# A change to a kernel

A Trainium2 kernel in Tile. Each change is traced through the code before it is run; then its result is given, and at the end why.

## The inputs

From the reference program:

~~~python
D_MODEL = 1024
BATCH = 1
SEQ = 256
DEPTH = 1
DEC_BATCH = 8
DEC_SEQ = 4
PAST_LEN = 2048
PAGE_SIZE = 128
D_CONV = D_MODEL // 2
CONV_WIDTH = 31
D_SSM = D_MODEL // 2
SSM_GROUP = 16
SSM_GROUPS = D_SSM // SSM_GROUP
SSM_STATE = 64
N_EXPERTS = 32
TOP_K = 4
D_FF = D_MODEL
SWIGLU_LIMIT = 7.0
SWIGLU_ALPHA = 1.702
DT_MIN = 1e-3
DT_MAX = 1e-1
LN_EPS = 1e-5
DN_ALPHA = (2 * DEPTH) ** 0.25
DN_BETA = (8 * DEPTH) ** -0.25
IN_COLS = 2 * D_CONV + D_SSM + 2 * D_MODEL
kernel_name = "gated_conv_s5_moe_decoder_step"
_first_inputs = setup_inputs
_narrow_inputs = setup_inputs
~~~

The reference program's inputs, by name, type and shape:

~~~text
x_prompt: float32 [1, 256, 1024]
x_sample: float32 [8, 4, 1024]
state_conv: float32 [1, 8, 30, 512]
state_ssm_re: float32 [1, 8, 32, 64]
state_ssm_im: float32 [1, 8, 32, 64]
c_prompt: float32 [1, 1024]
c_sample: float32 [8, 1024]
w_ada: float32 [1, 1024, 6144]
b_ada: float32 [1, 6144]
w_in: float32 [1, 1024, 3584]
b_in: float32 [1, 3584]
w_dw: float32 [1, 31, 512]
b_dw: float32 [1, 512]
conv_ln_g: float32 [1, 512]
conv_ln_b: float32 [1, 512]
w_pw: float32 [1, 512, 1024]
b_pw: float32 [1, 1024]
lam_re: float32 [1, 32, 64]
lam_im: float32 [1, 32, 64]
log_dt: float32 [1, 32]
b_re: float32 [1, 32, 64, 16]
b_im: float32 [1, 32, 64, 16]
c_re: float32 [1, 32, 16, 64]
c_im: float32 [1, 32, 16, 64]
d_skip: float32 [1, 32, 16]
w_sv: float32 [1, 512, 1024]
b_sv: float32 [1, 1024]
w_sg: float32 [1, 512, 1024]
b_sg: float32 [1, 1024]
w_out: float32 [1, 1024, 1024]
b_out: float32 [1, 1024]
ln1_g: float32 [1, 1024]
ln1_b: float32 [1, 1024]
w_router: float32 [1, 1024, 32]
b_router: float32 [1, 32]
w1: float32 [1, 32, 1024, 2048]
b1: float32 [1, 32, 2048]
w2: float32 [1, 32, 1024, 1024]
b2: float32 [1, 32, 1024]
ln2_g: float32 [1, 1024]
ln2_b: float32 [1, 1024]
~~~

## The kernel

This version passes the check below. Parts that the changes do not touch are left out, as marked.

~~~python
import concourse.bass as bass
from concourse import mybir
F32 = mybir.dt.float32
I32 = mybir.dt.int32
U32 = mybir.dt.uint32
BF16 = mybir.dt.bfloat16
F32R = mybir.dt.float32r
AF = mybir.ActivationFunctionType
ALU = mybir.AluOpType
PSUM = bass.MemoryType.PSUM
P = 128
LEAD, KEEP = 2, 4
ON = {"B00": "V", "B01": "V", "B20": "V", "B21": "V", "B31": "V", "C10": "V", "C11": "V", "C20": "V", "C21": "V", "C30":
      "V", "C31": "V", "C40": "V", "C41": "V", "H2": "G", "L11": "V", "M0": "G", "M1": "G", "M2": "G", "R00": "V", "R01": "G",
      "R11": "G", "R21": "G", "R31": "G", "T00": "V", "T01": "A", "T02": "V", "T03": "A", "T10": "V", "T11": "A", "T20": "V",
      "T21": "A", "T30": "V", "T32": "V", "U01": "A", "U02": "V", "U03": "V", "U11": "A", "U12": "V", "U22": "V", "U23": "V",
      "U30": "G", "U32": "V", "W0": "V", "W2": "V", "W4": "V", "a0": "G", "a2": "G", "b01": "V", "b02": "V", "b03": "V", "b11":
      "V", "b20": "V", "b21": "V", "b22": "V", "b23": "V", "b30": "G", "b32": "G", "b33": "V", "g2": "G", "l2": "G", "l5": "G",
      "l6": "G", "m5": "V", "m7": "V", "n31": "G", "n33": "G", "n51": "G", "o0": "V", "o2": "V", "o3": "V", "o6": "V", "o7": "V",
      "p2": "G", "p6": "G", "pw4": "V", "q10": "G", "q11": "G", "q12": "G", "q15": "G", "q2": "G", "q5": "G", "q9": "G", "s1":
      "G", "sg2": "G", "sv0": "G", "x0": "V", "x1": "V", "x2": "V", "x3": "V", "y00": "A", "y10": "A", "y12": "A", "y21": "V",
      "y22": "A", "y31": "V", "z0": "V", "z1": "V", "z2": "V", "z3": "V", "z4": "V", "z6": "V"}
ORDER = """C3 w0 C2 C0 W0 C1 s0 s1 w1 W1 s2 w2 W2 s3 U0 g0 U1 U3 U2 w3 m t C4 a0 D3 W3 S0 r m D1 S1 S2 L0 D1 R0 L1 R1 m m g1 R2 a1 T m
# ... lines 24 to 27 left out
MED = {"hh0": 0, "mg0": 0, "hh1": 1, "mg1": 1, "cb": 2, "mgh0": 2, "cs": 3, "mgh1": 3, "bb": 4, "H0": 4, "ge": 4, "sq": 4,
       "vh": 4, "xsq0": 4, "H1": 5, "yh": 5, "xa0": 5, "zs": 6, "rs": 6, "xa1": 6, "U": 7, "sv2": 7,
       "xsq1": 7, "b1m": 2, "v": 8, "hm0": 8, "scr": 7, "r4": 9, "yx": 9, "hm1": 9}
SBUF = 212 * 1024 - 4352
MAGIC = 12582912.0
TWO_PI = 6.283185
ALPHA = 2.0 ** 0.25
EPS = 1e-5
ENG = mybir.EngineType
NE = 32
NB = 9
TAIL = 0
NONE = 512
class Mem:
    def __init__(self, nc, size):
        nc.alloc_sbuf_tensor("sbuf", (P, size // 4), F32, side="right")
        self.nc, self.base, self.size, self.n = nc, nc.sbuf_top, size, 0
    def at(self, off, shape, dt, name):
        self.n += 1
        return self.nc.alloc_sbuf_tensor_at(f"{name}.{self.n}", list(shape), dt, offset=self.base + off)[:]
class Region:
    def __init__(self, mem, lo, hi):
        self.mem, self.lo, self.hi, self.tags = mem, lo, hi, {}
    def take(self, size):
        o = self.lo
        self.lo += -(-size // 32) * 32
        assert self.lo <= self.hi, (self.lo, self.hi)
        return o
    def reserve(self, tag, size, bufs=1):
        if tag not in self.tags:
            self.tags[tag] = [self.take(size) for _ in range(bufs)]
        return self.tags[tag]
    def tile(self, shape, dt, name, tag=None, bufs=1):
        size = 2 if dt == BF16 else 4
        for n in shape[1:]:
            size *= n
        o = self.reserve(tag or name, size, bufs)
        o.append(o.pop(0))
        return self.mem.at(o[-1], shape, dt, name)
class Slots:
    def __init__(self, mem, offs, words):
        self.mem, self.ready, self.words, self.held = mem, list(offs), words, {}
    def get(self, name, at=0):
        assert self.ready and name not in self.held, (name, list(self.held))
        self.held[name] = self.ready.pop(self.ready.index(at) if at else 0)
        return self.view(name, name)
    def view(self, name, new, lo=0, n=None):
        return self.mem.at(self.held[name] + 4 * lo, (P, n or self.words), F32, new)
    def free(self, *names):
        self.ready += [self.held.pop(n) for n in names]
def front(tc, A, O, cst, wr, mo, ms, fp, pm, hp, hl, h2, h2d, cm, posm, cnt, modd, rsc, b1h):
# ... lines 79 to 82 left out
    def psum(name, bufs=4, tag="mm"):
        return pm.tile([P, 512], F32, tag=tag, bufs=bufs, name=name)
    def tr(name):
        return psum(name, 3, "tr")
    def small(shape, name, dt=F32, r=fp):
        return r.tile(shape, dt, name)
    o = fp.take(2240)
    early, late = (Region(fp.mem, o, o + 2240) for _ in range(2))
    def med(name, shape=(4, 288), low=None):
        n = 1
        for d in shape:
            n *= d
        t = (ms.view(name, low) if low else ms.get(name, mo[MED[name]]))[:, 0:n]
        if len(shape) == 2:
            return t.rearrange("p (a b) -> p a b", a=shape[0])
        return t.rearrange("p (a b c) -> p a b c", a=shape[0], b=shape[1])
    def part(name, new, i, n):
        return ms.view(name, f"{new}{i}", 288 * n * i, 288 * n).rearrange("p (a b) -> p a b", a=n)
    def h512(name):
        return fp.tile([P, 512], F32, tag="sg", bufs=2, name=name)
    def split(x, hi, lo, e=nc.vector):
        nc.scalar.copy(hi.bitcast(F32R), x)
        e.tensor_tensor(lo.bitcast(F32R), x, hi, op=ALU.subtract)
    def on(key, least="V"):
        return {"V": V, "G": g, "A": nc.scalar}[ON.get(key, least)]
    def cp(key, out, in_, least="A"):
        e = on(key, least)
        (e.copy if e is nc.scalar else e.tensor_copy)(out, in_)
    def wsplit(name, x, half, k, e):
        hi = fp.tile([P, 1024], F32, tag="hi", bufs=3, name=f"{name}h{half}")
        lo = wr.view(name, f"{name}l{half}", 1024 * half, 1024)
        split(x[:, 1024 * half:1024 * half + 1024], hi, lo, e)
        return [y.rearrange("p (k n) -> p k n", k=k) for y in (hi, lo)]
    def mm3(out, w, x, ks=None, late=False):
        n = len(w)
        for k in ks or range(n):
            (wh, wl), (xh, xl) = ([a.bitcast(F32R) for a in p] for p in (w[k], x[k]))
            nc.tensor.matmul(out, wh, xh, start=k == 0, stop=False)
            nc.tensor.matmul(out, wh, xl, start=False, stop=False)
            if not late:
                nc.tensor.matmul(out, wl, xh, start=False, stop=k == n - 1)
        for k in range(n) if late else ():
            nc.tensor.matmul(out, w[k][1].bitcast(F32R), x[k][0].bitcast(F32R), start=False, stop=k == n - 1)
    def tp(out, in_):
        n = in_.shape[0]
        nc.tensor.transpose(out, in_, ident[0:n, 0:n])
    q = nc.scalar
    g = nc.gpsimd
    V = nc.vector
# ... lines 132 to 135 left out
    def load_ada0(k):
        wada.append(slot(f"wada0_{k}"))
        nc.sync.dma_start(wada[k], A["w_ada"][0, k * P:(k + 1) * P, 0:2048])
# ... lines 139 to 159 left out
    def vcol(n, j):
        return vt[:, off[n] + j:off[n] + j + 1]
    def vcols(n, k=8):
        return vt[:, off[n]:off[n] + k]
# ... lines 164 to 170 left out
    def mod_k(ps, k, w):
        for c in range(4):
            nc.tensor.matmul(ps[32 * c:32 * c + 32, :], cT[:, k, :], w[:, c * 512:c * 512 + 512],
                             start=k == 0, stop=k == 7, tile_position=(0, 32 * c))
    def mod_end(gi, m):
        pt = tr(f"tm{gi}")
        for i in range(4):
            tp(pt[:, i * P:i * P + P], m[:, i * P:i * P + P])
        o = small([P, 16, 9], f"md{gi}")
        tt(o.rearrange("p (c i) s -> p c i s", c=4), pt.rearrange("p (i c s) -> p c i s", i=4, c=4)[:, :, :, 0:9],
           vt[:, 16 * gi:16 * gi + 16].rearrange("p (c i) -> p c i", c=4).unsqueeze(3).to_broadcast([P, 4, 4, 9]), op=ALU.add)
        return o
# ... lines 183 to 199 left out
    def frac(x, tmp):
        V.tensor_scalar(tmp, x, MAGIC, None, op0=ALU.add)
        V.tensor_scalar(tmp, tmp, MAGIC, None, op0=ALU.subtract)
        tt(x, x, tmp, op=ALU.subtract)
# ... lines 204 to 237 left out
    def bc16(x):
        return x.unsqueeze(2).to_broadcast([P, 16, 16])
# ... lines 240 to 245 left out
    Q = [slot("Qre").rearrange("p (a s c) -> p a s c", a=16, s=4),
# ... lines 247 to 257 left out
    G = ((slice(0, 64), slice(0, 16)), (slice(64, 128), slice(16, 32)))
# ... lines 259 to 280 left out
    H = [med(f"H{i}", (16, 73)) for i in range(2)]
# ... lines 282 to 284 left out
    W = [slot(f"W{i}").rearrange("p (a q) -> p a q", a=16) for i in range(2)]
    def w_tr(n, ps):
        i, j = n // 4, n % 4
        for a in range(4):
            tp(ps[:, a * P:a * P + P], Q[i][:, 4 * j + a].rearrange("p s c -> p (s c)"))
        return n, ps
    def w_out(n, ps):
        i, j = n // 4, n % 4
        cp(f"W{n}", W[i][:, 4 * j:4 * j + 4], ps.rearrange("p (a q) -> p a q", a=4))
# ... lines 294 to 315 left out
    def weights():
        for nm in ORDER:
# ... lines 318 to 323 left out
            elif s == "q":
                yield nm, "w_in", 6 + j // 2, j % 2, 8
            elif s == "o" and j % 2 == 0:
                for n in ("sg", "sv"):
                    yield f"{n}{j}", f"w_{n}", j // 4, j // 2 % 2, 4
            elif s == "p" and j in (0, 2, 4, 6):
                yield f"pw{j}", "w_pw", j // 4, j // 2 % 2, 4
        for j in range(8):
            yield f"o{j}", "w_out", j // 2, j % 2, 8
    loads, nw, seen, md_n = [], 0, set(), 0
    for nm in ORDER:
        if nm == "m" and md_n % 9 < 8:
            loads.append((nw, 1, "w_ada", 8 + md_n // 9 * 8 + md_n % 9))
        md_n += nm == "m"
# ... lines 338 to 340 left out
    for i, (nm, n, b, *_) in enumerate(halves):
        if (n, b) not in seen:
            seen.add((n, b))
            loads.append((i - LEAD, 0, n, b))
# ... lines 345 to 347 left out
    def pump(n=None, b=None):
        while loads and (len(wr.ready) > KEEP or n and (n, b) not in loaded):
            m, i = loads.pop(0)
            t = loaded[m, i] = slot(f"{m}{i}")
            nc.sync.dma_start(t, A[m][i] if m != "w_ada" else A[m][0, i % 8 * P:(i % 8 + 1) * P, i // 8 * 2048:(i // 8 + 1) * 2048])
        return loaded.get((n, b))
    ws, todo, half = {}, iter(halves), {}
    def ahead(n=1):
        for _ in range(n):
            x = next(todo, None)
            if x:
                nm, n_, b, h, k = x
                ws[nm] = wsplit(f"{n_}{b}", pump(n_, b), h, k, on(nm, "G" if nm[0] in "po" else "V")) + [f"{n_}{b}"]
    def used(j):
        n = ws.pop(j)[2]
        half[n] = half.get(n, 0) + 1
        if half[n] == 2:
            wr.free(n)
# ... lines 366 to 369 left out
    for k in range(10):
        if k < 8:
# ... lines 372 to 375 left out
            else:
                e.tensor_scalar(x, x, md0[:, 8 + k, 0:1], md0[:, k, 0:1], op0=ALU.mult, op1=ALU.add)
        if k % 2 and k > 2:
            n = (k - 3) // 2
            split(hp[n], hh[n // 2][:, n % 2 * 2:n % 2 * 2 + 2], hl[n], on(f"M{n}"))
# ... lines 381 to 396 left out
    def proj(nm, x=hx, ps=None, ks=None):
        ps = ps or psum(f"z{nm}")
        h, l, _ = ws[nm]
        mm3(ps[:, 0:288], [(h[:, k], l[:, k]) for k in range(8)], x, ks, nm == "s0")
        if not ks or 7 in ks:
            used(nm)
        return ps[:, 0:288]
    ahead(3)
    cb = med("cb", (4, 286))
    cs = med("cs", (4, 8, 34))
# ... lines 407 to 412 left out
    U = med("U", (16, 72))
    X = {}
    def st_s(j):
        ps = proj(f"s{j}")
        nc.scalar.activation(zs[:, j], ps, AF.Identity, bias=vcol("b_in", 8 + j))
        ahead()
    def st_w(n):
        X[f"w{n}"] = [w_tr(i, tr(f"tW{i}")) for i in (2 * n, 2 * n + 1)]
    def st_W(n):
        for x in X[f"w{n}"]:
            w_out(*x)
        if n == 3:
            wr.free("Qre", "Qim")
    def st_C(k):
        make_cl(k)
        if k == 4:
            wr.free("pb")
            ms.free("s4a", "s4b")
    def st_U(r):
        for s in range(4):
            o = U.rearrange("p (j r) n -> p r j n", r=4)[32 * s:32 * s + 32, r]
            i_ = zs.rearrange("p j (n s) -> p s j n", s=4)[32 * r:32 * r + 32, s]
            cp(f"U{r}{s}", o, i_, "G" if s % 2 else "A")
    def st_g(j):
        pg = proj(f"g{j}")
        X["sg"] = h512(f"sgl{j}")[:, 0:288]
        nc.scalar.activation(X["sg"], pg, AF.Sigmoid, bias=vcol("b_in", 4 + j))
        ahead()
    def st_a(j):
        pa, sg = proj(f"a{j}"), X["sg"]
        V.scalar_tensor_tensor(cb[:, j, 30:286], pa[:, 0:256], vcol("b_in", j), sg[:, 0:256], op0=ALU.add, op1=ALU.mult)
        V.scalar_tensor_tensor(cs[:, j, :, 30:34], pa[:, 256:288].rearrange("p (s i) -> p s i", i=4), vcol("b_in", j),
                               sg[:, 256:288].rearrange("p (s i) -> p s i", i=4), op0=ALU.add, op1=ALU.mult)
        ahead()
    def st_e(_):
        g.dma_start(O["conv_s"], cs[:, :, :, 4:34])
        g.dma_start(O["conv_p"], cb[:, :, 256:286])
    v = []
    def vt_(j):
        if not v:
            v.append(med("v"))
        return v[0][:, j, 0:256] if isinstance(j, int) else v[0][:, j, 0:256]
    def conv2(j):
        V.tensor_scalar(vt_(j), cb[:, j, 0:256], wd[:, 0, j:j + 1], vcol("b_dw", j), op0=ALU.mult, op1=ALU.add)
        yield
        for k in range(1, 31):
            V.scalar_tensor_tensor(vt_(j), cb[:, j, k:k + 256], wd[:, k, j:j + 1], vt_(j), op0=ALU.mult, op1=ALU.add)
            yield
    def conv1(j, n):
        for k in range(31):
            t = fp.tile([P, n, 256], F32, tag="tap", bufs=2, name=f"tap{k}") if k else vt_(slice(j, j + n))
            for i in range(n):
                nc.scalar.activation(t[:, i], cb[:, j + i, k:k + 256], AF.Identity, scale=wd[:, k, j + i:j + i + 1],
                                     bias=0.0 if k else vcol("b_dw", j + i))
            if k:
                g.tensor_tensor(vt_(slice(j, j + n)), vt_(slice(j, j + n)), t, op=ALU.add)
            yield
    taps = {"D": (x for j in range(2) for x in conv2(j)), "A": conv1(2, 2)}
    def st_D(n):
        for _ in range(n):
            next(taps["D"], None)
    def st_A(n):
        for _ in range(n):
            next(taps["A"], None)
    vs = small([P, 4, 8, 4], "vs")
    def st_x(i):
        w = X[f"x{i}"] = slot(f"win{i}")
        t = w[:, 0:992].rearrange("p (s i k) -> p s i k", s=8, i=4)
        c = cs[:, i]
        c = bass.AP(tensor=c.tensor, offset=c.offset, ap=[c.ap[0], [34, 8], [1, 4], [1, 31]])
        w = wd[:, :, i].unsqueeze(1).unsqueeze(1).to_broadcast([P, 8, 4, 31])
        on(f"x{i}", "G").tensor_tensor(t, c, w, op=ALU.mult)
    def st_X(i):
        t = X[f"x{i}"][:, 0:992].rearrange("p (s i k) -> p s i k", s=8, i=4)
        V.tensor_reduce(vs[:, i], t, axis=mybir.AxisListType.X, op=ALU.add)
        wr.free(f"win{i}")
    gts = {}
    def gt(j):
        j = (j + 8) % 16
        if j // 6 not in gts:
            gts[j // 6] = slot(f"gt{j // 6}")
        return gts[j // 6][:, (j % 6) * 288:(j % 6) * 288 + 288]
    def st_q(j):
        ps = proj(f"q{j}")
        nc.scalar.activation(gt(j), ps, AF.Sigmoid, bias=vcol("b_in", 12 + j))
        ahead()
        X["gates"] = X.get("gates", 0) + 1
        if X["gates"] == 16:
            ms.free("hh0", "hh1")
    def st_m(_):
        next(steps)
    ssm = small([P, 2, 16, 8], "ssm")
    def st_S(n):
# ... lines 506 to 511 left out
        S = []
        for i in range(2):
            ps = psum(f"S{a0}_{i}")
            for a in range(na):
                nc.tensor.matmul(ps[:, a * 72:a * 72 + 72], W[i][:, a0 + a], U[:, a0 + a], start=True, stop=True)
            S.append(ps[:, 0:na * 72].rearrange("p (a n) -> p a n", a=na))
        sl = slice(a0, a0 + na)
# ... lines 519 to 526 left out
    def scan(i):
        wro = X["wro"]
        V.tensor_tensor_scan(wro[:, i * 1024:i * 1024 + 1024], X["r4"], wro[:, i * 1024:i * 1024 + 1024], 0.0, op0=ALU.mult, op1=ALU.add)
    after = (slice(1, 64), slice(0, 63)), (slice(72, 73), slice(63, 64))
    def st_r(_):
        X["r4"] = med("r4", (16, 64)).rearrange("p a n -> p (a n)")
        r4v = X["r4"].rearrange("p (a n) -> p a n", a=16)
        nc.scalar.copy(r4v, mag[:, 3].unsqueeze(2).to_broadcast([P, 16, 64]))
        g.memset(r4v[:, :, 0:1], 0.0)
# ... lines 536 to 572 left out
    def st_L(i):
        clt.append(slot(f"CL{i}").rearrange("p (a k c) -> p a k c", k=4, a=16))
        g.memset(clt[i], 0.0)
        for n, (rr, cc) in enumerate(G):
            cp(f"L{i}{n}", clt[i][rr, :, :, cc], cld[i][rr])
        if i:
            wr.free("CLd")
    def st_t(_):
        X["T"] = slot("T").rearrange("p (a q) -> p a q", a=16)
        g.memset(X["T"], 0.0)
        X["dg"] = h512("dg")[0:32].rearrange("p (a c) -> p a c", a=16)
        tt(X["dg"], ident[0:32, 0:32].unsqueeze(1).to_broadcast([32, 16, 32]), dsk.unsqueeze(2).to_broadcast([32, 16, 32]), op=ALU.mult)
    def st_T(_):
        ps, T, dg = psum("T"), X["T"], X["dg"]
        pv = ps.rearrange("p (j q) -> p j q", j=4)
        for j in range(4):
            for n in range(5):
                for r in range(4):
# ... lines 591 to 594 left out
                    elif n == 2:
                        nc.tensor.matmul(o[:, 0:32], ident[0:32, 0:32], dg[:, a], start=False, stop=True, **pos)
                    else:
                        nc.tensor.matmul(o[:, 32:P], bq[:, n - 3, a], clt[n - 3][:, a, 0:3].rearrange("p k c -> p (k c)"),
# ... lines 599 to 603 left out
    def st_y(r):
# ... lines 605 to 607 left out
        for j in range(4):
            a = 4 * j + r
            nc.tensor.matmul(ps[:, j], X["T"][:, a], U[:, a], start=True, stop=False)
            for i in range(2):
                nc.tensor.matmul(ps[:, j], clt[i][:, a].rearrange("p k c -> p (k c)"), H[i][:, a, 0:72], start=False, stop=i == 1)
# ... lines 613 to 637 left out
    def proj4(nm, j, x):
        h, l, _ = ws[f"{nm}{j - j % 2}"]
        c = slice(j % 2 * P, j % 2 * P + P)
        ps = psum(f"{nm}{j}")
        mm3(ps[:, 0:288], [(h[:, k, c], l[:, k, c]) for k in range(4)], x)
        if j % 2:
            used(f"{nm}{j - 1}")
            ahead()
        return ps[:, 0:288]
    def mg(j):
        return X["mg"][j][:, 0]
# ... lines 649 to 652 left out
    def st_M(_):
        g1c, a2, b2 = md[1][:, 0:8], md[2][:, 0:8], md[1][:, 8:16]
        X.update(g1c=g1c, a2=a2, b2=b2)
        g.tensor_tensor(gb, g1c, vcols("b_out").unsqueeze(2).to_broadcast(b9), op=ALU.mult)
        g.tensor_scalar(a2, a2, 1.0, None, op0=ALU.add)
        g.tensor_tensor(t9, a2, vcols("ln1_b").unsqueeze(2).to_broadcast(b9), op=ALU.mult)
        g.tensor_tensor(b2, b2, t9, op=ALU.add)
        g.tensor_tensor(a2, a2, vcols("ln1_g").unsqueeze(2).to_broadcast(b9), op=ALU.mult)
        g.tensor_scalar(lga[:, 0:8], vcols("ln1_g"), ALPHA, None, op0=ALU.mult)
        g.tensor_scalar(lga[:, 8:16], vcols("ln1_b"), ALPHA, None, op0=ALU.mult)
    def b84(x, h):
        return x[:, 4 * h:4 * h + 4, 1:9].unsqueeze(3).to_broadcast([P, 4, 8, 4])
    def smp(x):
        return x[:, :, 256:288].rearrange("p j (s i) -> p j s i", i=4)
# ... lines 667 to 681 left out
    def st_E(_):
        st_D(100)
        st_A(100)
        fp.tags["hi"].insert(0, min(fp.tags["tap"]))
        ms.free("cb", "cs")
        X["on512"] = small([P, P], "on512", r=late2)
        g.memset(X["on512"], 1.0 / 512.0)
        g.tensor_tensor(v[0][:, :, 256:288].rearrange("p j (s i) -> p j s i", i=4), vs,
                        vcols("b_dw", 4).unsqueeze(2).unsqueeze(3).to_broadcast([P, 4, 8, 4]), op=ALU.add)
# ... lines 691 to 704 left out
    M = (P, P, 32)
    lgt = small([P, 3, 32], "lgt", r=late)
    lgb = small([P, 3, 32], "lgb", r=late)
    def st_i(_):
        wrt = X["wrt"] = small([P, 8, 32], "wrt", r=late2)
        q.dma_start(wrt, A["w_router"][0].rearrange("(k p) e -> p k e", p=P))
        X["brt"] = small([P, 32], "brt", r=late)
        q.dma_start(X["brt"], A["b_router"].to_broadcast([P, 32]))
        X["tri"] = small([P, P], "tri", r=late2)
        q.dma_start(X["tri"], A["params"][:, 480:608])
    def st_I(_):
# ... lines 716 to 723 left out
        X["h2b"] = fp.tile([P, 2, 1024], F32, "h2b", "tab")
# ... lines 725 to 727 left out
    def st_h(i):
        m = M[i + 1]
        for h in range(2):
            ps = psum(f"h2b{i}_{h}")
            for k in range(4):
                nc.tensor.matmul(ps[0:m, k * P:k * P + P], X["bb"][i][:, 4 * h + k], ident, start=True, stop=True)
            nc.scalar.copy(X["h2b"][0:m, i, 512 * h:512 * h + 512], ps[0:m])
        ps = psum(f"lgb{i}")
        for k in range(8):
            nc.tensor.matmul(ps[0:m, 0:32], X["bb"][i][:, k], X["wrt"][:, k], start=k == 0, stop=k == 7)
        for t in (2,) if i else (0, 1):
            tt(lgb[0:m, t], ps[0:m, 0:32], X["brt"][0:m], op=ALU.add)
# ... lines 740 to 777 left out
    def st_k(_):
        ps = tr("g2")
        tp(ps[0:72, 0:P], md[2][:, 8:16].rearrange("p c s -> p (c s)"))
        g2 = h512("g2")[0:72, 0:P]
        nc.scalar.copy(g2, ps[0:72, 0:P])
        nc.sync.dma_start(modd.rearrange("s (c p) -> c s p", c=8), g2)
# ... lines 784 to 814 left out
    def mean_mm(j):
        nc.tensor.matmul(pmu[:, 0:288], on1k, xa[j // 4][:, j % 4], start=j == 0, stop=j == 7)
# ... lines 817 to 820 left out
    for j in range(8):
        ps = first[j][:, 0:288] if j < 3 else proj(f"o{j}", mp)
        ahead()
        xj = xa[j // 4][:, j % 4]
        V.scalar_tensor_tensor(xj[:, 0:256], ps[:, 0:256], g1c[:, j, 0:1], xj[:, 0:256], op0=ALU.mult, op1=ALU.add)
        ts = late.tile([P, 8, 4], F32, tag="ts", bufs=2, name=f"ts{j}")
# ... lines 827 to 839 left out
    def quads(ps, w, x, h, cols):
        for i in range(4):
            nc.tensor.matmul(ps[32 * i:32 * i + 32, cols], w[i], x[h][:, i, cols], start=h == 0, stop=h == 1, tile_position=(0, 32 * i))
# ... lines 843 to 858 left out
    for i, r in enumerate((cst["pm32"][:, 0:1], cst["pm32"])):
        for t in range(3):
            nc.tensor.matmul(ps[0:M[t], 96 + t:97 + t] if i == 0 else ps[0:M[t], 32 * t:32 * t + 32], ev[i][:, t * P:t * P + M[t]], r,
                             start=True, stop=True)
    nc.scalar.activation(rsc[:, 0:2], ps[:, 96:98], AF.Sqrt, bias=cst["eps"])
    nc.scalar.activation(rsc[0:32, 2:3], ps[0:32, 98:99], AF.Sqrt, bias=cst["eps"][0:32])
# ... lines 865 to 873 left out
    def to_rows(t, h):
        ps, m = psum(f"th{t}_{h}"), M[t]
        for i in range(4):
            tp(ps[0:m, i * P:i * P + P], hm[h][:, i, t * P:t * P + m])
        c = slice(512 * h, 512 * h + 512)
        V.scalar_tensor_tensor(h2[0:m, t, c], ps[0:m], rsc[0:m, t:t + 1], h2b[0:m, t // 2, c], op0=ALU.mult, op1=ALU.add)
# ... lines 880 to 896 left out
    to_rows(0, 1)
    nc.tensor.matmul(ps, tri, msk, start=True, stop=False)
    nc.tensor.matmul(ps[:, 1:3], ones[:, 0:1].to_broadcast([P, P]), msk[:, 0:1].to_broadcast([P, 2, 32]), start=False, stop=False)
    nc.tensor.matmul(ps[:, 2], ones[:, 0:1].to_broadcast([P, P]), msk[:, 1], start=False, stop=True)
    V.tensor_copy(cnt[32:33], ps[32:33, 2])
    V.scalar_tensor_tensor(posm, ps, 1.0, msk, op0=ALU.add, op1=ALU.mult)
# ... lines 903 to 920 left out
def moe(tc, sb, wring, pm, ident, iotaj, h2, h2d, h2off, cm, posm, cnt, b1s3, sel, place, acc, accs, w1, w2, tail, pre, ln_rows, first, final):
# ... lines 922 to 924 left out
    def at_(o, shape, name):
        return sb.mem.at(o, shape, F32, name)
    def bank(tag, name):
        return pm.tile([P, 512], F32, tag=tag, bufs=1, name=name)
    o_ac, o_g1, o_sg, o_ht, o_yp, o_y1, o_g, o_gst, o_ac2, o_atx, o_tab = (
        place[n] for n in ("acts", "g1", "sg", "ht", "ysp", "y1", "G", "gst", "acts2", "atx", "tab"))
    acts = [at_(o + 1024 * j, [P, 256], f"acts{2 * i + j}") for i, o in enumerate((o_ac, o_ac2, o_ac2 + 2048)) for j in range(2)]
    ats = [at_(o + 1024 * j, [P, 256], f"at{2 * i + j}") for i, o in enumerate((o_sg, o_atx)) for j in range(2)]
    gs, gsx = (at_(h2off + 4096 * i, [P, 1024], f"gs{i}") for i in range(2))
    ht, htx = at_(o_ht, [P, 8, P], "ht"), at_(h2off + 8192, [P, 8, P], "htx")
    tabs = [(t[:, 0:2], t[:, 2:3].bitcast(U32)) for t in (at_(o_tab + 32 * i, [P, 3], f"tab{i}") for i in range(5))]
    ysp = at_(o_yp, [P, 1024], "ysp")
    ysx = at_(o_y1, [P, 1024], "ysx")
    wt = {}
    b1v = b1s3.rearrange("p (u c n) -> p u c n", u=2, c=4)
    todo = [(e, i) for e in range(NE) for i in range(12)]
    at = (NE - 1) * 12 + TAIL
    todo[at:at] = [(NE, i) for i in range(len(tail))]
    def load(n):
        for e, i in todo[:n]:
            t = wring.get(f"w_{e}_{i}").rearrange("p (h d) -> p h d", h=2)
            if e == NE:
                tail[i](t)
            elif i < 8:
                nc.sync.dma_start(t.rearrange("p h d -> p (h d)"), w1[e, i * P:(i + 1) * P, :])
            else:
                nc.sync.dma_start(t, w2[e, (i - 8) * 2 * P:(i - 7) * 2 * P, :].rearrange("(h p) d -> p h d", p=P))
            wt.setdefault(e, []).append(t)
        del todo[:n]
    def done(e, ks):
        wring.free(*(f"w_{e}_{k}" for k in ks))
        load(len(ks))
    def onehot(e, lo=None, o=o_g):
        s = at_(o, [P, 3, P], f"S_{e}_{lo}")
        if lo is None:
            o, bc = s.rearrange("p t (n s) -> p t n s", n=2), [P, 3, 2, 64]
            i, x = iotaj[:, 0:64].unsqueeze(1).unsqueeze(2), posm[:, :, e:e + 2].unsqueeze(3)
        else:
            o, bc = s, [P, 3, P]
            i, x = iotaj[:, lo:lo + P].unsqueeze(1), posm[:, :, e:e + 1]
        nc.vector.tensor_tensor(o, i.to_broadcast(bc), x.to_broadcast(bc), op=ALU.is_equal)
        return s
    def lists(e, s, tab, pair):
        nm, n = f"_{e}_{pair}", 4 if pair else 2
        (tf, ti), ps = tab, pm.tile([P, 512], F32, tag="m", bufs=2, name=f"li_{e}_{pair}")
        for t in range(3):
            nc.tensor.matmul(ps[:, 0:n], s[:, t], cm[:, t].rearrange("p e c -> p (e c)")[:, 2 * e:2 * e + n], start=t == 0, stop=t == 2)
        nc.vector.tensor_scalar(tf[:, 0:1], ps[:, 1:2], float(NONE), None, op0=ALU.add)
        nc.vector.tensor_copy(ti, tf[:, 0:1])
        for i in range(2) if pair else ():
            nc.vector.tensor_copy(tf[64 * i:64 * i + 64, 1:2], ps[64 * i:64 * i + 64, 2 * i:2 * i + 1])
        if not pair:
            nc.vector.tensor_copy(tf[:, 1:2], ps[:, 0:1])
    def fetch(g, tab):
        nc.gpsimd.indirect_dma_start(out=g, out_offset=None, in_=h2d, in_offset=bass.IndirectOffsetOnAxis(ap=tab[1], axis=0),
                                     bounds_check=287, oob_is_err=False)
    def columns(nm, gs=gs):
        for h in range(2):
            tp = pm.tile([P, 4, P], F32, tag="m", bufs=2, name=f"gt{nm}_{h}")
            for i in range(4):
                nc.tensor.transpose(tp[:, i], gs[:, P * (4 * h + i):P * (4 * h + i) + P], ident)
            (nc.vector.tensor_copy if h else nc.scalar.copy)(ht[:, 4 * h:4 * h + 4], tp)
    def columns_x(nm, m):
        r = slice(64 * m, 64 * m + 64)
        tp = pm.tile([P, 8, 64], F32, tag="m", bufs=2, name=f"gt{nm}")
        for k in range(8):
            nc.tensor.transpose(tp[:, k], gsx[r, P * k:P * k + P], ident[r, r])
        nc.scalar.copy(htx[:, :, r], tp)
    def silu(nm, a, g, m=0):
        g1 = at_(o_g1 + 1024 * m, [P, 256], f"g1{nm}")
        nc.vector.tensor_scalar_min(g1, g[:, 0:256], 7.0)
        sg = at_(o_sg + 1024 * m, [P, 256], f"sg{nm}")
        nc.scalar.activation(sg, g1, AF.Sigmoid, scale=1.702)
        nc.vector.tensor_scalar(a, g[:, 256:512], -7.0, 7.0, op0=ALU.max, op1=ALU.min)
        nc.vector.scalar_tensor_tensor(a, a, 1.0, g1, op0=ALU.add, op1=ALU.mult)
        nc.vector.tensor_tensor(a, a, sg, op=ALU.mult)
    def ff1_mm(e, h, w, outs, fill={}):
        for c, (o, tp) in enumerate(outs):
            nc.tensor.matmul(o, sel[0:96, e:e + 1].to_broadcast([96, w]), b1v[0:96, :, c, :], start=True, stop=False, tile_position=tp)
        for k in range(8):
            if k in fill:
                fill[k]()
            wk = wt[e][k].rearrange("p u (c n) -> p c u n", c=4)
            for c, (o, tp) in enumerate(outs):
                nc.tensor.matmul(o, h[:, k], wk[:, c], start=False, stop=k == 7, tile_position=tp)
    def ff1(e, b, fill={}):
        gu = bank("ABC"[b and 1 + b % 2], f"gu_{e}_{b}")
        outs = [(gu[32 * c:32 * c + 32, :].rearrange("p (u n) -> p u n", u=2), (0, 32 * c)) for c in range(4)]
        h = htx[:, :, 32 * b - 64:32 * b - 32] if b > 1 else ht[:, :, 64 * (e % 2) + 32 * b:64 * (e % 2) + 32 * b + 32]
        ff1_mm(e, h, 32, outs, fill)
        silu(f"_{e}_{b}", acts[b], gu, b % 2)
    def act_tr(nm, bs, tag="D"):
        tp = bank(tag, f"at{nm}")
        for m, (a, t) in enumerate(bs):
            for h in range(2):
                o = 256 * m + 128 * h
                nc.tensor.transpose(tp[:, o:o + P], a[:, h * P:h * P + P], ident)
        for m, (a, t) in enumerate(bs):
            nc.scalar.copy(t, tp[:, 256 * m:256 * m + 256])
    def ff2(e, b, ys, r, fill={}):
        y = bank("CBA"[b and 1 + b % 2], f"y_{e}_{b}")
        at = ats[b if b < 2 else 2 + b % 2]
        for kt in range(8):
            if kt in fill:
                fill[kt]()
            c, h = kt // 2, kt % 2
            for q in range(4):
                nc.tensor.matmul(y[32 * q:32 * q + 32, 0:256], at[:, h * P + 32 * c:h * P + 32 * c + 32],
                                 wt[e][8 + c][:, h, 256 * q:256 * q + 256], start=kt == 0, stop=kt == 7, tile_position=(0, 32 * q))
        for q in range(4):
            i, s = slice(32 * q, 32 * q + 32), slice(256 * q, 256 * q + 256)
            if e + 1 == NE and b < 2:
                nc.vector.tensor_tensor(wt[NE][0][r:r + 32, 0, s], y[i, 0:256], wt[NE][1][i, 0, s], op=ALU.mult)
            (nc.vector.tensor_copy if q % 2 and b else nc.scalar.copy)(ys[r:r + 32, s], y[i, 0:256])
    def gates(o, nm, tab):
        g = at_(o, [P, 288], f"gst{nm}")
        nc.vector.tensor_scalar(g, iotaj[:, 0:288], tab[0][:, 0:1], tab[0][:, 1:2], op0=ALU.is_equal, op1=ALU.mult)
        return g
    def scatter(nm, gst, ys, gated=False):
        for t in range(2):
            for n in range(2):
                sc = pm.tile([P, 512], F32, tag="sc", bufs=2, name=f"sc{nm}_{t}_{n}")
                nc.tensor.matmul(sc, gst[:, t * P:t * P + P], ys[:, n * 512:n * 512 + 512], start=True, stop=True)
                a = acc[:, t, n * 512:n * 512 + 512]
                if gated:
                    u = at_(o_g1, [P, 512], f"u{nm}_{t}_{n}")
                    nc.vector.tensor_tensor(u, sc, wt[NE][1][:, 0, n * 512:n * 512 + 512], op=ALU.mult)
                    sc = u
                nc.vector.tensor_tensor(a, a, sc, op=ALU.add)
        ss = pm.tile([P, 512], F32, tag="sc", bufs=2, name=f"ss{nm}")
        for c in range(4):
            nc.tensor.matmul(ss[32 * c:32 * c + 32, 0:256], gst[:, 256:288], ys[:, c * 256:c * 256 + 256],
                             start=True, stop=True, tile_position=(0, 32 * c))
        ss = ss[:, 0:256]
        if gated:
            u = at_(o_atx, [P, 256], f"us{nm}")
            nc.vector.tensor_tensor(u, ss, wt[NE][1][:, 1, 256:512], op=ALU.mult)
            ss = u
        nc.vector.tensor_tensor(accs, accs, ss, op=ALU.add)
    def more(e, reg):
        nm, tab = f"_{e}_m", tabs[4]
        lists(e, onehot(e, 192), tab, 0)
        fetch(gsx, tab)
        def part(m):
            columns_x(f"{nm}{m}", m)
            gu = [bank("BC"[i], f"gu{nm}{m}_{i}") for i in range(2)]
            ff1_mm(e, htx[:, :, 64 * m:64 * m + 64], 64,
                   [(gu[c // 2][64 * (c % 2):64 * (c % 2) + 64, :].rearrange("p (u n) -> p u n", u=2), (0, 64 * (c % 2))) for c in range(4)])
            for i in range(2):
                silu(f"{nm}{m}_{i}", ats[2 + i], gu[i], i)
            act_tr(f"{nm}{m}", list(zip(ats[2:], ats[:2])))
            y = bank("B", f"y{nm}{m}")
            for kt in range(8):
                c, h = kt // 2, kt % 2
                for q in range(2):
                    nc.tensor.matmul(y[64 * q:64 * q + 64, :], ats[c // 2][:, h * P + 64 * (c % 2):h * P + 64 * (c % 2) + 64],
                                     wt[e][8 + c][:, h, 512 * q:512 * q + 512], start=kt == 0, stop=kt == 7, tile_position=(0, 64 * q))
            for q in range(2):
                nc.scalar.copy(ysx[64 * m:64 * m + 64, 512 * q:512 * q + 512], y[64 * q:64 * q + 64, :])
        part(0)
        with tc.If(reg > 256):
            part(1)
        scatter(nm, gates(o_atx, nm, tab), ysx, e + 1 == NE)
    def hint(e, reg, half, b):
        tc.mark_branch_hint_location(f"{half}{e}_{b}", hint=reg > 32 * b, engines=engs)
    def tokens(e):
        reg = nc.values_load(cnt[32:33, e:e + 1], engines=with_pool, min_val=0, max_val=288)
        hint(e, reg, "a", 1)
        return reg
    def rest(e, reg, half, f, b=1):
        with tc.If(reg > 32 * b, label=f"{half}{e}_{b}"):
            if b < 5:
                hint(e, reg, half, b + 1)
            end = f(b)
            if b < 5:
                rest(e, reg, half, f, b + 1)
            if end:
                end()
    def ph1(e, reg):
        def f(b):
            if b in (2, 4):
                columns_x(f"_{e}_{b}", b // 2 - 1)
            ff1(e, b)
            if b == 5:
                with tc.If(reg > 192):
                    more(e, reg)
        rest(e, reg, "a", f)
        hint(e, reg, "b", 1)
        ff1(e, 0, {5: lambda: act_tr(f"_{e}_1", list(zip(acts[1:3], ats[1:3])))})
    def ph2(e, reg):
        def first():
            ff2(e, 1, ysp, 64 * (e % 2) + 32)
        def f(b):
            fill = {}
            if b < 5:
                fill[4] = lambda: act_tr(f"_{e}_{b + 1}", [(acts[b + 1], ats[2 + (b + 1) % 2])])
            ff2(e, b, ysx, 32 * b - 64, fill)
        with tc.If(reg > 32, label=f"b{e}_1"):
            hint(e, reg, "b", 2)
            with tc.If(reg > 64, label=f"b{e}_2") as two:
                hint(e, reg, "b", 3)
                nm = f"_{e}_x"
                gst = gates(o_g, nm, tabs[2 + e % 2])
                f(2)
                rest(e, reg, "b", f, 3)
                first()
                scatter(nm, gst, ysx, e + 1 >= NE)
            with two.Else():
                first()
        return None if e + 1 == NE else tokens(e + 1)
    steps = pre()
    load(len(wring.ready))
    def step(n=1):
        for _ in range(n):
            if "xa" in wring.held and next(steps, 0) == 0:
                load(1)
    with tc.manual_schedule(engines={ENG.PE, ENG.DVE, ENG.Activation, ENG.Pool}):
        s, sx = onehot(0, o=o_sg), onehot(0, 64)
        reg = tokens(0)
        for h in range(2):
            g = pm.tile([P, 512], F32, tag="m", bufs=2, name=f"ga{h}")
            for t in range(3):
                nc.tensor.matmul(g, s[:, t], h2[:, t, 512 * h:512 * h + 512], start=t == 0, stop=t == 2)
            (nc.vector.tensor_copy if h else nc.scalar.copy)(acc[:, 0, 512 * h:512 * h + 512], g)
        columns("_0", acc[:, 0])
        lists(0, s, tabs[0], 1)
        lists(0, sx, tabs[2], 0)
        for t in (accs, ysp[0:64], ysx, *acts[1:], acc, gsx, gs):
            nc.gpsimd.memset(t, 0.0)
        fetch(gsx, tabs[2])
        for e in range(NE):
            last, j = e + 1 == NE, e // 2
            if not last:
                s = onehot(e + 1, 64)
            ph1(e, reg)
            done(e, range(8))
            if e % 2 == 0 and e:
                scatter(f"_{e}", gst, ysp)
            if not last:
                lists(e + 1, s, tabs[2 + (e + 1) % 2], 0)
                fetch(gsx, tabs[2 + (e + 1) % 2])
            reg = ph2(e, reg)
            if e:
                step()
            if e == 1 or e and e % 2 == 0:
                gst = gates(o_gst, f"_{e}", tabs[j % 2])
            if e % 2 == 0 and e + 2 < NE:
                lists(e + 2, onehot(e + 2), tabs[(j + 1) % 2], 1)
                fetch(gs, tabs[(j + 1) % 2])
            if e == NE - 2:
                x, g = wt[NE]
                for t in range(2):
                    nc.gpsimd.tensor_tensor(acc[:, t], acc[:, t], g[:, 0], op=ALU.mult)
                    nc.gpsimd.tensor_tensor(acc[:, t], acc[:, t], x[:, t], op=ALU.add)
                nc.gpsimd.tensor_tensor(accs, accs, g[:, 1, 256:512], op=ALU.mult)
                nc.gpsimd.tensor_tensor(accs, accs, g[:, 1, 0:256], op=ALU.add)
            if last:
                nc.gpsimd.tensor_tensor(wt[NE][0][0:64, 0], ysp[0:64], wt[NE][1][0:64, 0], op=ALU.mult)
                ln_rows()
            act_tr(f"_{e}", [(acts[0], ats[0])])
            if last:
                nc.scalar.activation(at_(o_g, [P, 1], "sqrt"), ident[:, 0:1], AF.Sqrt)
                p1 = first("")
            elif e % 2:
                columns(f"_{e + 1}")
            ff2(e, 0, ysp, 64 * (e % 2))
            done(e, range(8, 12))
            if last:
                final("", p1, gst, wt[NE][0][:, 0], ysp, wt[NE][1])
            if e == 0:
                step(3)
                nc.gpsimd.memset(ysp[64:128], 0.0)
def kernel_body(tc, A, O, ring):
    nc = tc.nc
    mem = Mem(nc, SBUF)
    cp = Region(mem, 0, 33 * 1024 + 512)
    with tc.tile_pool(name="dram", bufs=1, space=bass.MemoryType.DRAM) as dr:
        cc = cp.tile([P, 480], F32, name="consts")
        nc.scalar.dma_start(cc, A["params"][:, 0:480])
        ones = cp.tile([P, 4], F32, name="ones")
        nc.vector.memset(ones, 1.0)
        eps = cp.tile([P, 1], F32, name="eps")
        nc.vector.memset(eps, EPS)
        cst = {"ident": cc[:, 0:128], "iota": cc[:, 128:448], "pm32": cc[:, 448:480], "ones": ones, "eps": eps, "lga": cp.tile([P, 16], F32, name="lga")}
        o = cp.take(12288)
        hp, hl = ([mem.at(o + 2304 * i, [P, 2, 288], F32, f"{n}{i}") for i in range(4)] for n in ("hp", "hl"))
        h2off = o
        h2 = mem.at(h2off, [P, 3, 1024], F32, "h2")
        cm = cp.tile([P, 3, 32, 2], F32, name="cm")
        comb = cm[:, :, :, 0]
        posm = cp.tile([P, 3, 32], F32, name="posm")
        cnt = cp.tile([P, 32], I32, name="cnt")
        sel = cp.tile([P, 32], BF16, name="sel")
        nc.vector.tensor_copy(sel, cc[:, 448:480])
        rsc = cp.tile([P, 3], F32, name="rsc")
        b1h = cp.tile([P, 2048], BF16, name="b1h")
        h2d = dr.tile([288, 1024], F32, name="h2d")
        modd = dr.tile([9, 1024], F32, name="modd")
        x1d = dr.tile([256, 1024], F32, name="x1d")
        xsd = dr.tile([P, 256], F32, name="xsd")
        wr = Slots(mem, [cp.take(0) + 8192 * i for i in range(ring)], 2048)
        o = cp.lo + 8192 * ring
        fp, sb = Region(mem, o, SBUF), Region(mem, o, SBUF)
        mo = [fp.take(4672) for _ in range(4)]
        fp.reserve("hi", 4096, 3)
        fp.reserve("tap", 2048, 2)
        m6 = [fp.take(4672) for _ in range(6)]
        mo += [m6[i] for i in (0, 4, 5, 1, 2, 3)]
        fp.reserve("tab", 8192)
        ms = Slots(mem, mo, 1168)
        with tc.tile_pool(name="fps", bufs=1, space=PSUM) as pm:
            with tc.manual_schedule(engines={ENG.PE, ENG.DVE, ENG.Activation, ENG.Pool}):
                xa, lga = front(tc, A, O, cst, wr, mo, ms, fp, pm, hp, hl, h2, h2d, cm, posm, cnt, modd, rsc, b1h)
        with tc.tile_pool(name="mps", bufs=1, space=PSUM) as pm:
            place = {}
            def put(end, **sizes):
                for n, size in sizes.items():
                    place[n] = sb.take(size)
                assert sb.lo <= end, (sb.lo, end)
                sb.lo = end
            wr.ready += [sb.take(8192) for _ in range((m6[4] - sb.lo) // 8192)]
            put(m6[4], acts=2048, accs=1024, G=1536)
            wr.ready.append(sb.take(8192))
            wr.get("xa", m6[4])
            put(m6[5] + 4672, gst=1152)
            put(SBUF, acts2=4096, atx=2048, acc=8192, ysp=4096, y1=4096, g1=2048, ht=4096, sg=2048, tab=160)
            acc = mem.at(place["acc"], [P, 2, 1024], F32, "acc")
            accs = mem.at(place["accs"], [P, 256], F32, "accs")
            b2s = mem.at(place["ysp"], [96, 1024], F32, "b2")[64:96]
            nc.gpsimd.dma_start(b2s, A["b2"][0])
            ident = cst["ident"]
            def pre():
                ps = pm.tile([P, 512], F32, tag="m", bufs=2, name="cbt")
                for t in range(3):
                    nc.tensor.transpose(ps[0:32, t * P:t * P + P], comb[:, t, :], ident)
                cbt = mem.at(place["sg"], [96, 288], F32, "cbts")[64:96]
                nc.scalar.copy(cbt, ps[0:32, 0:288])
                for t in range(2):
                    for n in range(2):
                        ps = pm.tile([P, 512], F32, tag="sc", bufs=2, name=f"b2_{t}_{n}")
                        nc.tensor.matmul(ps, cbt[:, t * P:t * P + P], b2s[:, n * 512:n * 512 + 512], start=True, stop=True)
                        a = acc[:, t, n * 512:n * 512 + 512]
                        nc.vector.tensor_tensor(a, a, ps, op=ALU.add)
                ps = pm.tile([P, 512], F32, tag="sc", bufs=2, name="b2_s")
                for c in range(4):
                    nc.tensor.matmul(ps[32 * c:32 * c + 32, 0:256], cbt[:, 256:288], b2s[:, c * 256:c * 256 + 256],
                                     start=True, stop=True, tile_position=(64, 32 * c))
                nc.vector.tensor_tensor(accs, accs, ps[:, 0:256], op=ALU.add)
                yield
                ps = pm.tile([P, 512], F32, tag="sc", bufs=2, name="rsb")
                dg = mem.at(place["G"], [P, 3, P], F32, "dg")
                for t in range(3):
                    m = P if t < 2 else 32
                    nc.vector.tensor_scalar(dg[0:m, t, 0:m], ident[0:m, 0:m], rsc[0:m, t:t + 1], None, op0=ALU.mult)
                    nc.tensor.matmul(ps[:, t * P:t * P + m], ones[0:m, 0:1].to_broadcast([m, P]), dg[0:m, t, 0:m], start=True, stop=True)
                for j in range(8):
                    x = xa[j // 4][:, j % 4]
                    nc.vector.tensor_tensor(x, x, ps[:, 0:288], op=ALU.mult)
                    nc.gpsimd.tensor_scalar(x, x, lga[:, j:j + 1], lga[:, 8 + j:9 + j], op0=ALU.mult, op1=ALU.add)
                yield
                ys = mem.at(place["acts2"], [P, 1024], F32, "x1s")
                for t in range(2):
                    for h in range(2):
                        ps = pm.tile([P, 512], F32, tag="m", bufs=2, name=f"tx{t}_{h}")
                        for i in range(4):
                            nc.tensor.transpose(ps[:, i * P:i * P + P], xa[h][:, i, t * P:t * P + P], ident)
                        nc.scalar.copy(ys[:, 512 * h:512 * h + 512], ps)
                    nc.scalar.dma_start(x1d[t * P:t * P + P], ys)
                    if t:
                        break
                    ps = pm.tile([P, 512], F32, tag="m", bufs=2, name="txs")
                    xs = mem.at(place["G"], [P, 256], F32, "x1ss")
                    for j in range(8):
                        c, i = j // 2, j % 2
                        nc.tensor.matmul(ps[32 * c:32 * c + 32, i * P:i * P + P], xa[j // 4][:, j % 4, 256:288], ident,
                                         start=True, stop=True, tile_position=(0, 32 * c))
                    nc.scalar.copy(xs, ps[:, 0:256])
                    nc.scalar.dma_start(xsd, xs)
                    yield
                wr.free("xa")
            def tail_x(t):
                nc.sync.dma_start(t, x1d.rearrange("(t p) d -> p t d", t=2))
            def tail_g(t):
                nc.sync.dma_start(t[:, 0], modd[0:1, 0:1024].to_broadcast([P, 1024]))
                nc.sync.dma_start(t[:, 1, 0:256], xsd)
                for c in range(4):
                    n = slice(256 * c, 256 * c + 256)
                    nc.sync.dma_start(t[32 * c:32 * c + 32, 1, 256:512], modd[1:9, n].unsqueeze(1).to_broadcast([8, 4, 256]))
                    for i, w in enumerate(("ln2_g", "ln2_b")):
                        nc.sync.dma_start(t[32 * c:32 * c + 32, 1, 512 + 256 * i:768 + 256 * i], A[w][:, n].to_broadcast([32, 256]))
            lnt = mem.at(h2off, [P, 2, 1024], F32, "lnt")
            yp = O["y_prompt"].rearrange("b (t p) d -> p (b t) d", p=P)
            H = [slice(0, 512), slice(512, 1024)]
            def ln_rows():
                for i, n in enumerate(("ln2_g", "ln2_b")):
                    nc.sync.dma_start(lnt[:, i], A[n].to_broadcast([P, 1024]))
            def psum(name, tag):
                return pm.tile([P, 512], F32, tag=tag, bufs=1 + (len(tag) > 1), name=name)
            def first(nm):
                p1 = [psum(f"s1{h}{nm}", "AB"[h]) for h in range(2)]
                for h in range(2):
                    nc.tensor.matmul(p1[h], ident, acc[:, 1, H[h]], start=True, stop=False)
                return p1
            def final(nm, p1, gst, ysg, ys, g):
                V = nc.vector
                m4 = mem.at(place["G"], [P, 4, 32], F32, "m4")
                sts = [mem.at(place["y1"] + 64 * t, [P, 2, 6], F32, f"fst{t}") for t in range(2)]
                mvs = [mem.at(place["y1"] + 128 + 32 * t, [P, 4], F32, f"fmv{t}") for t in range(3)]
                sq = mem.at(place["y1"] + 256, [P, 16], F32, "fsq")
                u = mem.at(place["g1"], [P, 256], F32, "ul")
                def share(t, h, ps, first=True):
                    nc.tensor.matmul(ps, gst[:, t * P:t * P + P], ysg[:, H[h]], start=first, stop=True)
                def rstd(mv, var):
                    nc.scalar.activation(mv[:, 2:3], var, AF.Sqrt, bias=eps)
                    return lambda: V.reciprocal(mv[:, 2:3], mv[:, 2:3])
                def norm(out, s, mv, gg, bb):
                    V.scalar_tensor_tensor(out, s, mv[:, 0:1], gg, op0=ALU.subtract, op1=ALU.mult)
                    V.scalar_tensor_tensor(out, out, mv[:, 2:3], bb, op0=ALU.mult, op1=ALU.add)
                def norm_p(out, s, mv, gg, bb, first=True):
                    if first:
                        V.tensor_scalar(mv[:, 3:4], mv[:, 0:1], mv[:, 2:3], -1.0, op0=ALU.mult, op1=ALU.mult)
                    nc.scalar.activation(out, s, AF.Identity, bias=mv[:, 3:4], scale=mv[:, 2:3])
                    nc.gpsimd.tensor_tensor(out, out, gg, op=ALU.mult)
                    nc.gpsimd.tensor_tensor(out, out, bb, op=ALU.add)
                p0 = [psum(f"s0{h}{nm}", "sc") for h in range(2)]
                for h in range(2):
                    share(0, h, p0[h])
                ss = psum(f"ss{nm}", "D")
                for c in range(4):
                    nc.tensor.matmul(ss[32 * c:32 * c + 32, 0:256], gst[:, 256:288], ys[:, c * 256:c * 256 + 256],
                                     start=True, stop=True, tile_position=(0, 32 * c))
                for h in range(2):
                    share(1, h, p1[h], False)
                V.tensor_scalar(m4, cst["pm32"].unsqueeze(1).to_broadcast([P, 4, 32]), 0.25, None, op0=ALU.mult)
                m4 = m4.rearrange("p c n -> p (c n)")
                for h in range(2):
                    V.tensor_tensor(acc[:, 0, H[h]], acc[:, 0, H[h]], p0[h], op=ALU.add)
                    V.bn_stats(sts[0][:, h], acc[:, 0, H[h]])
                V.bn_aggr(mvs[0][:, 0:2], sts[0])
                r0 = rstd(mvs[0], mvs[0][:, 1:2])
                V.tensor_tensor(u, ss[:, 0:256], g[:, 1, 256:512], op=ALU.mult)
                r0()
                for h in range(2):
                    norm_p(acc[:, 0, H[h]], acc[:, 0, H[h]], mvs[0], lnt[:, 0, H[h]], lnt[:, 1, H[h]], h == 0)
                V.tensor_tensor(accs, accs, u, op=ALU.add)
                V.bn_stats(sq[:, 0:6], accs)
                V.bn_aggr(sq[:, 8:10], sq[:, 0:6])
                mm = psum(f"fm{nm}", "sc")
                nc.tensor.matmul(mm[:, 0:1], m4, sq[:, 8:9], start=True, stop=True)
                V.bn_stats(sts[1][:, 0], p1[0])
                mv = mvs[2]
# ... lines 1376 to 1381 left out
                mm = psum(f"fv{nm}", "sc")
                nc.tensor.matmul(mm[:, 0:1], m4, sq[:, 11:12], start=True, stop=True)
                r1()
                r2 = rstd(mv, mm[:, 0:1])
# ... lines 1386 to 1394 left out
_RAW = ['x_prompt', 'x_sample', 'w_ada', 'w_router', 'b_router',
        'w1', 'b1', 'w2', 'b2', 'ln2_g', 'ln2_b']
_OUT = [('y_prompt', (1, 256, 1024)), ('y_sample', (128, 256)), ('states', (128, 2, 16, 9)),
        ('conv_s', (128, 4, 8, 30)), ('conv_p', (128, 4, 30))]
_RING = 12
def _layout(I):
    import numpy as np
    f = np.float32
    def cols(v):
        return v.reshape(-1, 128).T
    def gp(v):
        return v.reshape(16, 128).T
# ... lines 1407 to 1410 left out
    parts = [np.eye(128), np.broadcast_to(np.arange(320), (128, 320)), np.tile(np.eye(32), (4, 1)),
             np.triu(np.ones((128, 128)), 1),
             c.T.reshape(8, 128, 9).transpose(1, 0, 2).reshape(128, 72),
             gp(I['lam_re'][0]), gp(I['lam_im'][0]), gp(np.repeat(I['log_dt'][0], 64)), np.tile(I['d_skip'][0].reshape(16, 32).T, (4, 1))]
# ... lines 1415 to 1422 left out
    L = {n: I[n] for n in _RAW}
# ... lines 1424 to 1431 left out
def _unlayout(R):
    import numpy as np
    st = R['states'].reshape(2, 64, 2, 16, 9).transpose(2, 4, 3, 0, 1).reshape(2, 9, 32, 64)
    cs = R['conv_s'].transpose(2, 3, 1, 0).reshape(1, 8, 30, 512)
    cp = R['conv_p'].transpose(2, 1, 0).reshape(1, 1, 30, 512)
    c = np.ascontiguousarray
    return (R['y_prompt'], c(R['y_sample'].reshape(4, 8, 4, 256).transpose(1, 2, 0, 3)).reshape(8, 4, 1024), c(cp), c(st[0:1, 0:1]), c(st[1:2, 0:1]), c(cs), c(st[0:1, 1:]), c(st[1:2, 1:]))
def kernel(**inputs):
# ... lines 1440 to 1445 left out
    for name, a in _layout({n: np.asarray(v) for n, v in inputs.items()}).items():
        arrays[f"in_{name}_dram"] = a
        A[name] = nc.dram_tensor(f"in_{name}_dram", a.shape, mybir.dt.from_np(a.dtype), kind="ExternalInput").ap()
    for name, shape in _OUT:
        O[name] = nc.dram_tensor(f"out_{name}_dram", shape, F32, kind="ExternalOutput").ap()
# ... lines 1451 to 1455 left out
~~~

## The check

Each version is built for the chip and then run in the instruction-level simulator with its race detector on. The run must end, and the outputs must be finite and agree with the reference within bounds. A version can fail by a data race, a semaphore race, a deadlock, NaN or inf, wrong values, a read of memory that it has not written, or a refusal by the build. The simulator fills memory that was never written with NaN and refuses most reads of bytes that still belong to an earlier tile. Tile gives a tile its slot at its first write; tiles of one tag take their slots in the order in which the code first writes them, while other ready work may be reordered; a deadlock over slots is found when the kernel is built.

## Change 1, to the kernel above

~~~diff
--- before.py
+++ after.py
@@ -1152,25 +1152,30 @@
         for t in (accs, ysp[0:64], ysx, *acts[1:], acc, gsx, gs):
             nc.gpsimd.memset(t, 0.0)
         fetch(gsx, tabs[2])
+        ahead, sp = True, onehot(2, o=o_y1)
         for e in range(NE):
             last, j = e + 1 == NE, e // 2
             if not last:
                 s = onehot(e + 1, 64)
+            if ahead:
+                lists(e + 2, sp, tabs[(j + 1) % 2], 1)
+                fetch(gs, tabs[(j + 1) % 2])
+            if not last:
+                lists(e + 1, s, tabs[2 + (e + 1) % 2], 0)
             ph1(e, reg)
             done(e, range(8))
             if e % 2 == 0 and e:
                 scatter(f"_{e}", gst, ysp)
             if not last:
-                lists(e + 1, s, tabs[2 + (e + 1) % 2], 0)
                 fetch(gsx, tabs[2 + (e + 1) % 2])
             reg = ph2(e, reg)
             if e:
                 step()
             if e == 1 or e and e % 2 == 0:
                 gst = gates(o_gst, f"_{e}", tabs[j % 2])
-            if e % 2 == 0 and e + 2 < NE:
-                lists(e + 2, onehot(e + 2), tabs[(j + 1) % 2], 1)
-                fetch(gs, tabs[(j + 1) % 2])
+            ahead = e % 2 and e + 3 < NE
+            if ahead:
+                sp = onehot(e + 3, o=o_y1)
             if e == NE - 2:
                 x, g = wt[NE]
                 for t in range(2):
~~~

### Trace

1. The diff, hunk by hunk.
- Before the loop: `ahead, sp = True, onehot(2, o=o_y1)` writes a [P,3,128] fp32 one-hot, 1536 B per partition, at `place["y1"]`.
- Loop top: pair `lists(e + 2, sp, tabs[(j + 1) % 2], 1)` and `fetch(gs, ...)` move here; the single `lists(e + 1, s, tabs[2 + (e + 1) % 2], 0)` moves before `ph1`. Both use PSUM tag "m".
- After `scatter`: only `fetch(gsx, ...)` stays.
- After `gates`: on odd e with e + 3 < 32, `onehot(e + 3, o=o_y1)`.

2. Schedule of the pair work. `ahead` is true at the top of e=0 and after odd e up to 27, so lists run at e=0,2,...,28 for pairs 2,4,...,30. The old condition `e % 2 == 0 and e + 2 < NE` gave the same set. At e=29, 32 < 32 is false, so e=30 builds nothing.

3. Does the pair list overwrite a table still needed? At the top of e=2 (j=1) it writes tabs[0]. The last reader of tabs[0] for pair 0 is `gates(o_gst, ..., tabs[j % 2])` at e=1. At e=4 it writes tabs[1], last read by `gates` at e=2. At e=28 it writes tabs[1], read at e=30. The indices hold.

4. Is `gs` overwritten early? Pair e+2 lands in `gs` at the top of even e. The previous content was transposed by `columns(f"_{e + 1}")` at odd e-1; pair 0 uses `acc[:, 0]`. The reader precedes the fetch in program order, on the same tensor `gs0`.

5. The single tables. At the top of e the code writes tabs[2 + (e+1) % 2], and `ph2(e)` reads tabs[2 + e % 2]. At e=0: write tabs[3], read tabs[2]; at e=1 the reverse. `more` uses tabs[4] and rewrites `o_g`, which now happens after `lists` has consumed `s`. `fetch(gsx)` still follows `ph1` and the `columns_x` reads in it. The tables alternate correctly.

6. Who else lives at `o_y1`? `ysx = at_(o_y1, [P, 1024], "ysx")`, 4096 B. `Mem.at` makes a new named tensor at each call, so `S_2_None` aliases bytes 0..1535 of `ysx`, columns 0..383, on all 128 partitions. Order before the loop: `nc.gpsimd.memset(ysx, 0.0)`, then the VectorE `is_equal` into `sp`.

7. Is GpSimd's memset ordered before the VectorE write? The kernel aliases by offset throughout, for example `o_g` as `S_`, `gst`, `m4` and `dg` across engines. A race here stays possible but unshown.

8. Who reads `ysx` afterwards? Only `scatter(nm, gst, ysx, ...)` under `reg > 64`, and the scatter in `more` under `reg > 192`. The matmul takes `ys[:, n * 512:n * 512 + 512]` on all 128 partitions. `f(2)` writes only rows `32 * b - 64` = 0..31 under the name `ysx`; rows 32..63 are written only if reg > 96, and rows 96..127 only if reg > 160. For 64 < reg ≤ 160 the read covers rows whose columns 0..383 were last written as `S_..`, never rewritten as `ysx`. Before the change, those rows held the memset or earlier `ysx` writes under their own name.

9. Would the values be wrong? For empty slots the one-hot column is zero, so `tf[:, 1:2]` = 0 and the gate row is 0. The stale bytes are 0.0 or 1.0, finite, so the product is zero. The arithmetic survives; the objection is ownership, since the simulator refuses most reads of bytes belonging to another tile.

10. Is the branch taken? 288 tokens × top 4 = 1152 assignments over 32 experts gives a mean of 36. With independent routing the deviation is about 6, and 65 lies almost 5 deviations out. The 256 prompt tokens share one modulation row (`md[..][:, j, 0:1]`) and `b_router`, which skews counts per expert, so an expert above 64 is plausible. The input draw and router scale are not printed, so the count cannot be formed.

11. Later one-hot writes. At odd e the write follows `ph2(e)`'s `If` block, and `lists` reads `sp` at the top of e+1, before any `ysx` write in `ph1` or `ph2`. So `sp` is intact when read. Each rewrite again takes columns 0..383 from `ysx`, with no memset afterwards, so step 8 applies to every expert 0..31. In the printed part of `final`, `sts`, `mvs` and the first columns of `sq` are written before they are read; lines 1376 to 1381 are left out.

12. Operands and space. `is_equal` on VectorE into SBUF is legal, and no space is added. Tag "m" (bufs 2) tiles are each read out at once in `lists`, so no slot cycle forms.

13. Weighing. First in rank is the `scatter` read of `ysx` columns 0..383 that belong to `S_..`; it is certain on every schedule once one expert has 65 to 160 tokens. Second is the possible GpSimd/VectorE overlap of step 7. If no expert exceeds 64, `ysx` is never read and the version should pass. The forecast is a refused read of another tile's bytes, with a pass as the main alternative.

Verdict before the run: it reads memory that it has not written, or goes out of bounds (chance of passing: 42 in 100).

### Result

The version read memory that it had not written, or went out of bounds.

~~~text
RuntimeError: Attempt to read data for sbuf tensor ysx.369_2965 (id: 375) accessed memory that's potentially conflicting with
  - S_8_None.613_8897 (line 47, 
~~~

## Trying a fix

Step 8 found this: `scatter` reads `ysx.369_2965`, whose columns 0..383 `S_8_None.613_8897`, built at e=5 in `o_y1`, had taken; the message is cut after "line 47,". The one-hot needs 1536 bytes holding no lasting data. `o_g1` has 2048, and its later tenants write before reading.

~~~diff
--- before.py
+++ after.py
@@ -1153,5 +1153,5 @@
             nc.gpsimd.memset(t, 0.0)
         fetch(gsx, tabs[2])
-        ahead, sp = True, onehot(2, o=o_y1)
+        ahead, sp = True, onehot(2, o=o_g1)
         for e in range(NE):
             last, j = e + 1 == NE, e // 2
@@ -1176,5 +1176,5 @@
             ahead = e % 2 and e + 3 < NE
             if ahead:
-                sp = onehot(e + 3, o=o_y1)
+                sp = onehot(e + 3, o=o_g1)
             if e == NE - 2:
                 x, g = wt[NE]
~~~

`ysx` keeps its memset and its own rows. Between the one-hot after `ph2(e)` and `lists` at the next top, `act_tr`, `columns` and `ff2` leave `o_g1` alone; the next `silu` rewrites it before reading. No space is added. The remaining risks are the cross-engine reuse of `o_g1`, already relied on by `silu`, and a fault in the earlier list and fetch order that the first one hid. A pass is much likelier. Chance of passing: 87 in 100.

The patched version passed the check.

The run confirms that the pair one-hots can live at `o_g1`; it was not run on a chip. The patch cures the fault: `ysx` shares its bytes with no one-hot, and the early lists and fetches stay. A `silu` write to `g1` must now follow the matmuls of `lists` that read `sp`. The edit before the loop was not tested alone.

## Why change 1 failed

The rule is the checker's: bytes last written under another tile's name may as a rule not be read by a matmul such as `scatter`'s, whatever they hold. Before the change only the memset and the copies into `ysx` wrote there before `final`, so rows that `ff2` had not filled still belonged to `ysx`.

By the code, only the checker objects: the stale 0.0 and 1.0 values meet all-zero rows of `gst` (not run on a chip).

The trace in hindsight. Steps 8 and 11 decided it. Step 8's "never rewritten", step 11's "every expert" and step 13's "certain" are slightly too strong: an even expert with more than 160 tokens rewrites all 128 rows of `ysx`, so the next odd expert with 65 to 160 would read no `S_..` bytes.

The result settles step 10, which could not form the counts: a branch that reads `ysx` is taken, for expert 6 or 7, so some count exceeds 64. Step 7 left a race open, but Tile orders conflicting accesses to tensors that `alloc_sbuf_tensor_at` placed on shared bytes under different names in program order, as for one tensor, so the memset comes before the one-hot. Step 9's claim that the values survive is not run. Step 11's remark on `final` covered only its printed part.

To carry over. When a scratch tile is placed at another tile's offset, check whether that tile is read whole after being only partly rewritten, including reads inside data-dependent branches. Under this checker a buffer that relies on one early memset cannot lend bytes that a matmul reads again before they are rewritten under the buffer's own name, even where the stale rows are multiplied by zero.
